# A change to a kernel

A Trainium2 kernel in raw Bass. Each change is traced through the code before it is run; then its result is given, and at the end why.

## The inputs

From the reference program:

~~~python
D_MODEL = 2048
BATCH = 1
SEQ = 256
DEPTH = 1
N_MIXERS = 2
HEAD_DIM = 128
GDN_QK_HEADS = D_MODEL // HEAD_DIM
GDN_V_HEADS = 2 * GDN_QK_HEADS
GDN_CONV = 4
GDN_CHUNK = 64
GDN_DQK = GDN_QK_HEADS * HEAD_DIM
GDN_DV = GDN_V_HEADS * HEAD_DIM
GDN_CONV_CH = 2 * GDN_DQK + GDN_DV
GDN_IN = GDN_CONV_CH + GDN_DV + 2 * GDN_V_HEADS
NSA_Q_HEADS = D_MODEL // HEAD_DIM
NSA_KV_HEADS = NSA_Q_HEADS // 4
NSA_GROUP = NSA_Q_HEADS // NSA_KV_HEADS
N_BRANCH = 3
CMP_LEN = 32
CMP_STRIDE = 16
SLC_LEN = 64
SLC_TOP = 16
WINDOW = 512
NSA_QBLOCK = 64
NSA_DQ = NSA_Q_HEADS * HEAD_DIM
NSA_DKV = NSA_KV_HEADS * HEAD_DIM
NSA_IN = NSA_DQ + 6 * NSA_DKV + NSA_Q_HEADS * N_BRANCH
_FF_RAW = -(-8 * D_MODEL // 3)
D_FF = -(-_FF_RAW // 256) * 256
ROPE_THETA = 10000.0
POS_OFFSET_MAX = 32768
LN_EPS = 1e-5
NORM_EPS = 1e-6
ALPHA_DN = (2 * DEPTH) ** 0.25
BETA_DN = (8 * DEPTH) ** -0.25
CHUNK = 64
CONV_WIDTH = D_MODEL
CONV_K = 3
SSM_WIDTH = D_MODEL // 2
SSM_GROUP = 16
SSM_STATE = 64
def setup_inputs(seed=0):
    out = dict(first_inputs(seed))
    for name, value in second_inputs(seed + 1).items():
        if name != "x":
            out[name + "_2"] = value
    return out
def setup_inputs(seed=0):
    import zlib
    import numpy as np
    out = dict(_drawn_inputs(seed))
    spreads = {}
    factors = {'mod_b': 4.884,
     'ln_b': 3.617,
     'gdn_norm_w': 3.353,
     'norm_g_2': 5.887,
     'a_re_2': 64.0,
     'a_im_2': 64.0,
     'log_dt_2': 64.0,
     'b_re_2': 64.0,
     'b_im_2': 64.0,
     'c_re_2': 64.0,
     'c_im_2': 64.0,
     'b_glu_2': 200.0,
     'final_g_2': 22.039,
     'd_skip_2': 4.817,
     'w_glu_2': 7.005,
     'w_out_b_2': 4.262}
    for name, (base, spread) in spreads.items():
        noise = np.random.default_rng([zlib.crc32(name.encode()), seed]).standard_normal(out[name].shape)
        drawn = base * np.exp(spread * noise) if base else spread * noise
        out[name] = __import__('jax').numpy.asarray(drawn.astype(out[name].dtype))
    for name, factor in factors.items():
        out[name] = (out[name] * factor).astype(out[name].dtype)
    return out
~~~

## The kernel

This version passes the check below. Parts that the changes do not touch are left out, as marked.

~~~python
import math
from contextlib import ExitStack
import concourse.bass as bass
import concourse.mybir as mybir
F32 = mybir.dt.float32
F32R = mybir.dt.float32r
ALU = mybir.AluOpType
ACT = mybir.ActivationFunctionType
P = 128
T = 256
TT = T // P
D = 2048
KD = D // P
# ... lines 14 to 16 left out
VH = 4
GQ, GK, GV, GZ, GB, GA = 0, 2048, 4096, 8192, 12288, 12320
FF = 5632
KF = FF // P
# ... lines 21 to 33 left out
PEO = order("ssq", "rows", "gram", "ktok", "vt1", *[f"{a}{s}" for s in LEVELS for a in ("x", "tx")],
# ... lines 35 to 51 left out
CK_FB = CK_FF + 16
CK_FD = CK_FB + 24 * (KF // 4 - 1)
CK_HYB = CK_FD + 8
# ... lines 55 to 112 left out
def build(nc, A, out):
    ctx = ExitStack()
    with ctx:
# ... lines 116 to 141 left out
        arena = sb("arena", [P, ARENA])
# ... lines 143 to 224 left out
        h_s = [over("hh", h_at, KD, T), over("hl", x_at, KD, T)]
        res = arena[:, A1:B1].rearrange("p (t n) -> p t n", t=TT)
        at[0] = 0
        hg_s = split("hg", 0, 4)
        take(8 * T)
        sg = take(4, T)
        hgt = take(4, T)
# ... lines 232 to 275 left out
        uT = take(8, T)
# ... lines 277 to 322 left out
        def fl(x):
            return x.rearrange("p a b -> p (a b)")
        def halves(bank):
            return bank[:].rearrange("p (t n) -> p t n", t=TT)
        pg = [ctx.enter_context(nc.psum_tensor(f"pg{i}", [P, 1024], F32)) for i in range(2)]
        pd = [ctx.enter_context(nc.psum_tensor(f"pd{i}", [P, 1024], F32)) for i in range(2)]
# ... lines 329 to 365 left out
        s_hg = sem("s_hg")
# ... lines 367 to 385 left out
        s_sg = sem("s_sg")
# ... lines 387 to 391 left out
        s_hm = sem("s_hm")
        s_ht = sem("s_ht")
        s_dn = sem("s_dn")
# ... lines 395 to 437 left out
        def chain(eng, own):
            n = [0]
            def link(ins):
                n[0] += 1
                ins.then_inc(own, 1)
                eng.wait_ge(own, n[0])
            def restart():
                eng.sem_clear(own)
                n[0] = 0
            return link, restart
# ... lines 448 to 459 left out
        def _(sp):
# ... lines 461 to 465 left out
            def gdn_load(g, c):
                sp.wait_ge(s_low, g * NCH + (c + 1))
                grp, kp = chunk_of(g, c)
                dst, k = wraw[c % 4], slice(2 * kp, 2 * kp + 2)
                if grp == 0:
                    sp.dma_start(dst[:, :, 0:256], w_in[:, k, bass.ds(g * 256 + GQ, 256)]).then_inc(s_w[c % 4], 16)
                    sp.dma_start(dst[:, :, 256:512], w_in[:, k, bass.ds(g * 256 + GK, 256)]).then_inc(s_w[c % 4], 16)
                else:
                    sp.dma_start(dst, w_in[:, k, bass.ds(g * 512 + (GV if grp == 1 else GZ), 512)]).then_inc(s_w[c % 4], 16)
# ... lines 475 to 487 left out
            for c in range(NCH):
                sp.wait_ge(s_low, NIT * NCH + (c + 1))
                g, k = c // 12, slice(2 * (c % 12), 2 * (c % 12) + 2)
# ... lines 491 to 495 left out
            def load(j, per, c, src):
# ... lines 497 to 499 left out
                sp.dma_start(wraw[c % 4], src).then_inc(s_w[c % 4], 16)
            def loads(j, per, c, w, first, n, cols=0):
                for t in range(n):
                    src = w[:, 2 * t:2 * t + 2, first:]
                    load(j, per, c + t, src[:, :, bass.ds(cols, 512)])
# ... lines 505 to 515 left out
            with sp.Fori(0, KF // 4 - 2) as j:
# ... lines 517 to 519 left out
            loads(0, 0, CK_FD - 24, w_gu, FF - 512, 8)
            loads(0, 0, CK_FD - 16, w_gu, 2 * FF - 512, 8)
            for i, (late, n) in enumerate(LAST_DOWN):
                for t in range(2):
                    k = KF - 8 + 4 * late + 2 * t
                    load(0, 0, CK_FD - 8 + 2 * i + t, w_down[:, k:k + 2, n * 512:(n + 1) * 512])
# ... lines 526 to 543 left out
            for i, (t, half) in enumerate(((0, 0), (0, 1), (1, 1))):
                sp.wait_ge(s_fin, i + 1)
                cols = slice(1024 * half, 1024 * half + 1024)
# ... lines 547 to 549 left out
        def _(pool):
            link, restart = chain(pool, s_gg)
# ... lines 552 to 559 left out
            def low(g, c):
                pool.wait_ge(s_hi, g * NCH + (c + 1))
                nc.gpsimd.tensor_tensor(wl[c % RING][:], wraw[c % 4], wh[c % RING][:].bitcast(F32), ALU.subtract)\
# ... lines 563 to 587 left out
            def batch(it, last=False):
                restart()
                rows = gparts[:].bitcast(F32).unsqueeze(1).broadcast_to([P, VH, P])
                pick = pick4[:, bass.ds(it * VH, VH)].unsqueeze(2).broadcast_to([P, VH, P])
                nc.gpsimd.tensor_tensor(rowm[:], rows, pick, ALU.mult).then_inc(s_g, 1)
# ... lines 593 to 622 left out
            restart()
# ... lines 624 to 647 left out
            def tables(j, q):
# ... lines 649 to 660 left out
                tt(c, c, ta, ALU.subtract)
                tt(s, s, tb_, ALU.add).then_inc(s_tab, 1)
            def row_load(dst, src, sem):
                pool.dma_start(dst, src.unsqueeze(0).broadcast_to([P, D])).then_inc(sem, 16)
            def chunk_low(c):
                pool.wait_ge(s_hc, c + 1)
                pool.wait_ge(s_lc, c + 4)
                nc.gpsimd.tensor_tensor(wl[c % 4][:], wraw[c % 4], wh[c % 4][:].bitcast(F32), ALU.subtract)\
# ... lines 669 to 676 left out
            def powers():
                cs, sn, ta, tb_ = (prm[:, n, :] for n in (14, 8, 10, 11))
                tt = nc.gpsimd.tensor_tensor
                for er, ei in (early_powers[0:2], early_powers[2:4]):
# ... lines 681 to 683 left out
                    while n < 16:
# ... lines 685 to 688 left out
                        link(tt(er[:, :, n:2 * n], t0, t1, ALU.subtract))
# ... lines 690 to 695 left out
                        link(tt(cs, cs, ta, ALU.subtract))
                        link(tt(sn, tb_, tb_, ALU.add))
                        n *= 2
            restart()
# ... lines 700 to 708 left out
            def turns(j):
                restart()
                for q in range(8):
                    if q % 4 == 0:
# ... lines 713 to 716 left out
                        nc.gpsimd.tensor_copy(ucur[i], uT[:, t, :].squeeze(1))
# ... lines 718 to 726 left out
        def _(pe):
            def tr(dst, src):
                n = src.shape[0]
                return nc.tensor.transpose(dst, src, ident[0:n, 0:n])
# ... lines 731 to 751 left out
            for t, n in enumerate(V_ROWS):
                dst = pd[0][:, 512 + t * P:512 + t * P + n] if t < 4 else pd[1][:, 512:512 + n]
                m = tr(dst, vstage[0:n, t, :])
# ... lines 755 to 777 left out
            def gchunk(g, c):
# ... lines 779 to 790 left out
                if grp == 2:
                    for t in range(TT):
                        for k in range(2):
                            for i, (x, w) in enumerate(((0, wh), (0, wl), (1, wh))):
                                m = nc.tensor.matmul(halves(bank)[:, t, :], h_s[x][:, 2 * kp + k, t * P:(t + 1) * P],
# ... lines 796 to 802 left out
                for n in range(4):
                    if c == 0 and not first_g and n % 2 == 0:
                        pe.wait_ge(s_zo, 2 * g - 1 + n // 2)
                    for k in range(2):
                        for i, (w, x) in enumerate(((wh, 0), (wh, 1), (wl, 0))):
                            m = nc.tensor.matmul(bank[:, n * T:(n + 1) * T], w[c % RING][:, k, n * P:(n + 1) * P],
                                                 h_s[x][:, 2 * kp + k, :], skip_group_check=True,
# ... lines 810 to 812 left out
            def ochunk(c):
# ... lines 814 to 819 left out
                for h in range(TT):
                    if c == 0:
                        pe.wait_ge(s_zo, 2 * NIT - 1 + h)
                    for k in range(2):
                        for i, (x, w) in enumerate(((0, wh), (0, wl), (1, wh))):
                            m = nc.tensor.matmul(halves(pg[g])[:, h, :], o_s[x][:, 2 * kp + k, h * P:(h + 1) * P],
# ... lines 826 to 834 left out
            def gate_sums(c):
                for k in range(4 * c, 4 * c + 4):
                    for i, (a, x) in enumerate(((0, 0), (0, 1), (1, 0))):
                        m = nc.tensor.matmul(pd[0][0:2 * NH, 512:512 + T], wb[a][:, k * 64:(k + 1) * 64], h_s[x][:, k, :],
# ... lines 839 to 859 left out
            def delta(it):
# ... lines 861 to 874 left out
                for n in range(2):
                    V(("qn", "qkn")[n])
                    r = slice(2 * NH * n, 2 * NH * (n + 1))
# ... lines 878 to 904 left out
                def u_block(b, n):
                    r = slice(64 * (n % 2), 64 * (n % 2) + 64)
# ... lines 907 to 915 left out
                def x_step(s):
# ... lines 917 to 920 left out
                    else:
                        for b, n in each_block():
                            r = slice(64 * b, 64 * b + 64)
# ... lines 924 to 930 left out
                for s in LEVELS:
# ... lines 932 to 935 left out
                    for b, n in each_block():
                        half, i = crossed(b, n)
                        r = slice(64 * half, 64 * half + 64)
# ... lines 939 to 942 left out
                    if s == 32:
                        for n in range(8):
                            for b in range(2):
                                r = slice(64 * b, 64 * b + 64)
# ... lines 947 to 956 left out
                for n in range(8):
                    r = slice(64 * (n % 2), 64 * (n % 2) + 64)
# ... lines 959 to 1039 left out
            def tchunk(j, per, c, bank, act, k0, first, last, halfway=None):
                pe.wait_ge(s_lc, j * per + (c + 5))
                s = c % 4
                for h in range(TT):
                    for k in range(2):
                        for i, (x, w) in enumerate(((0, wh), (0, wl), (1, wh))):
                            m = nc.tensor.matmul(halves(bank)[:, h, :], act[x][:, k0 + k, h * P:(h + 1) * P],
# ... lines 1047 to 1052 left out
            def two_last(c, bank, act, k0, halfway):
                for h in range(TT):
                    for t in range(2):
# ... lines 1056 to 1058 left out
                        for k in range(2):
                            for i, (x, w) in enumerate(((0, wh), (0, wl), (1, wh))):
                                m = nc.tensor.matmul(halves(bank)[:, h, :], act[x][:, k0 + 2 * t + k, h * P:(h + 1) * P],
# ... lines 1062 to 1067 left out
            def tgroup(j, per, c, bank, act, n, need=None):
                for t in range(n):
                    if need:
                        need(t)
                    tchunk(j, per, c + t, bank, act, 2 * t, t == 0, t == n - 1)
# ... lines 1073 to 1097 left out
                    pe.wait_ge(s_v, NIT * len(VO))
                    for i in range(2):
                        m = row_of(pd[i], 2 * KD + 8 * i)
                    m.then_inc(s_pp, 1)
                if t == 15:
                    pe.wait_ge(s_ap, 1)
                    pe.wait_ge(s_raw, 48)
                    pe.wait_ge(s_craw[1], 128)
                    pe.wait_ge(s_vx, 1)
                    for c in range(3):
                        m = tr(pd[0][:, c * PAIRS:(c + 1) * PAIRS], araw[0:PAIRS, c, :])
                    m.then_inc(s_pp, 1)
                    for c in range(8):
                        m = tr(pd[1][:, c * P:(c + 1) * P], craw[1][:, c, :])
                    m.then_inc(s_pp, 1)
                if t == 19:
                    pe.wait_ge(s_craw[0], 128)
                    pe.wait_ge(s_ap, 2)
                    for c in range(8):
                        m = tr(pd[0][:, c * P:(c + 1) * P], craw[0][:, c, :])
                    m.then_inc(s_pp, 1)
                if t == 22:
                    pe.wait_ge(s_acc, LATE + 8)
                    pe.wait_ge(s_ap, 4)
                    for q in range(4):
                        m = tr(pd[0][:, 512 + q * P:512 + (q + 1) * P], late_acc[:, q * P:(q + 1) * P])
                    m.then_inc(s_late, 1)
                if t == 37:
                    pe.wait_ge(s_vp, 1)
                    pe.wait_ge(s_ap, 4)
                    for i in range(2):
                        for c in range(8):
                            m = tr(pd[i][:, c * P:(c + 1) * P],
                                   bbar[i][:, 4 * c:4 * c + 4, :].rearrange("p a b -> p (a b)"))
                    m.then_inc(s_pp, 1)
            def flip(n, p, src, bank):
                pe.wait_ge(s_xn, 5 * n + p + 1)
                for k in range(*PIECES[p]):
                    for h in range(TT):
                        m = tr(bank[:, k % 4 * T + h * P:k % 4 * T + (h + 1) * P], src[:, h, k * P:(k + 1) * P])
                m.then_inc(s_tr, 1)
            pe.wait_ge(s_ap, 7)
            pe.wait_ge(s_ev, 3)
            row_of(pg[0], 5 * KD).then_inc(s_pp, 1)
            row_of(pd[1], 5 * KD + 8).then_inc(s_pp, 1)
            flip(0, 0, res, pd[0])
            flip(0, 1, res, pd[0])
            flip(0, 2, res, pg[1])
            def normed(n, t, src, bank):
                if t == 2:
                    pe.wait_ge(s_ap, 9)
                    flip(n, 3, src, bank)
                if t == 4:
                    pe.wait_ge(s_hx, 5 * n + 2)
                    flip(n, 4, src, pd[0])
                pe.wait_ge(s_hn, 8 * n + t + 1)
            def down(j, per, c, it):
                pe.wait_ge(s_hg, it + 1)
                for n in range(4):
                    pe.wait_ge(s_dn, it * 4 + (n + 1))
                    for t in range(2):
                        tchunk(j, per, c + 2 * n + t, pd[n % 2], hg_s, 2 * t, t == 0, t == 1)
            def last_downs(it):
                for i, (late, n) in enumerate(LAST_DOWN):
                    if n == 0:
                        pe.wait_ge(s_hg, it + late + 1)
                    if not late:
                        pe.wait_ge(s_dn, it * 4 + (n + 1))
                    if i == 7:
                        two_last(CK_FD + 6, pd[1], h_s, 0, s_mid)
                    else:
                        for t in range(2):
                            tchunk(0, 0, CK_FD - 8 + 2 * i + t, pd[n % 2], (hg_s, h_s)[late], 2 * t,
                                   late == 0 and t == 0, late == 1 and t == 1)
                    if i == 0:
                        hidden_flip(it + 1, pg[0])
            def hidden_flip(it, bank):
                pe.wait_ge(s_hm, it + 1)
                for k in range(4):
# ... lines 1177 to 1191 stand in the diff
                gate_and_up(j, 24, CK_FB, j)
                down(j, 24, CK_FB + 16, j)
            gate_and_up(0, 0, CK_FD - 24, KF // 4 - 2)
            last_downs(KF // 4 - 2)
            flip(1, 0, xs, pd[0])
            flip(1, 1, xs, pd[0])
            flip(1, 2, xs, pg[1])
            def inverse_rows():
                pe.wait_ge(s_rs, 3 * TT)
                for t in range(TT):
                    m = nc.tensor.matmul(pd[0][:, t * P:(t + 1) * P], rs[:, TT + t:TT + t + 1].broadcast_to([P, P]),
                                         ident[:], start=True, stop=True)
                m.then_inc(s_rr, 1)
            def state_in(j, q):
                pe.wait_ge(s_cur, j * 2 + (q // 4 + 1))
                pe.wait_ge(s_h, j * 8 + (q + 2))
                for c in range(2):
                    for p in (q, q + 1):
                        r = slice(32 * (p % 4), 32 * (p % 4) + 32)
                        m = nc.tensor.matmul(pd[0][:, (p % 2) * 512 + c * T:(p % 2) * 512 + (c + 1) * T],
                                             bcur[q // 4][r, c, :], ucur[q // 4][r, :], start=True, stop=True)
                        if c == 1:
                            m.then_inc(s_xp, 1)
            def state_out(j, q):
                pe.wait_ge(s_h, j * 8 + (q + 4))
                if q % 4 == 0:
                    pe.wait_ge(s_yt, j * 2 + (q // 4 + 1))
                for c in range(2):
                    for p in (q, q + 1):
                        r = slice(32 * (p % 4), 32 * (p % 4) + 32)
                        m = nc.tensor.matmul(pd[1][r, (q // 4) * 512:(q // 4) * 512 + T], bcur[q // 4][:, 2 + c, r],
                                             hst[p % 2][:, c, :], start=(c == 0), stop=(c == 1))
                        if c == 1:
                            m.then_inc(s_yp, 1)
            def first_state():
                pe.wait_ge(s_rb, 1)
                state_in(0, 0)
            pe.sem_inc(s_yp, 8)
            group(0, 16, CK_HYB, pg[0], h_s, 8, lambda t: normed(1, t, xs, pd[1]))
            group(0, 16, CK_HYB + 8, pg[1], h_s, 8, lambda t: inverse_rows() if t == 5 else None)
            pe.wait_ge(s_ut, 1)
            group(1, 16, CK_HYB, pg[0], h_s, 8, lambda t: first_state() if t == 4 else None)
            pe.wait_ge(s_uz, 1)
            group(1, 16, CK_HYB + 8, pg[1], h_s, 8)
            def flip_tokens(src):
                for k in range(4):
                    for h in range(TT):
                        m = tr(pg[1][:, k * T + h * P:k * T + (h + 1) * P], halves(fl(src))[:, h, k * P:(k + 1) * P])
                return m
            def value_flip(j):
                pe.wait_ge(s_vo, j + 1)
                flip_tokens(cgb).then_inc(s_vf, 1)
            def gate_flip(j):
                pe.wait_ge(s_bg, j + 1)
                flip_tokens(szb).then_inc(s_bf, 1)
            pe.wait_ge(s_ut, 2)
            for j in range(4):
                for t in range(32):
                    if t == 0:
                        pe.wait_ge(s_za, j + 1)
                    if t == 8:
                        pe.wait_ge(s_ya, j + 1)
                    if t == 16:
                        pe.wait_ge(s_cg, j + 1)
                    if t == 24:
                        pe.wait_ge(s_co, j + 1)
                    if j == 0 and t < 8:
                        pe.wait_ge(s_hn, 17 + t // 2)
                    if j == 0 and t == 8:
                        pe.wait_ge(s_uz, 2)
                    tchunk(j, 32, CK_MIX + t, pg[(t // 8) % 2], h_s, 2 * (t % 8), t % 8 == 0, t % 8 == 7)
                    unit = 4 * j + t // 8
                    if t % 8 == 1:
                        state_out(j, t // 4)
                        if unit < 15:
                            state_in((unit + 1) // 4, 2 * ((unit + 1) % 4))
                    if t == 1 and j > 0:
                        gate_flip(j - 1)
                    if t == 17:
                        value_flip(j)
            pe.wait_ge(s_za, 5)
            tgroup(0, 0, CK_GA, pg[0], h_s, 8, lambda t: gate_flip(3) if t == 2 else None)
# ... lines 1274 to 1277 left out
            def tail(j, per, c, n, last=False, first=False):
                pe.wait_ge(s_gb, n + 1)
                tgroup(j, per, c, pd[1], h_s, 8)
                pe.wait_ge(s_m, n + 1)
                tgroup(j, per, c + 8, pd[0], ya_s, 8, (lambda t: pe.wait_ge(s_yal, t // 2 + 1)) if first else None)
# ... lines 1283 to 1286 left out
                tgroup(j, per, c + 16, pg[1], yg_s, 4)
                if not last:
                    pe.wait_ge(s_gate, n + 1)
                    tgroup(j, per, c + 20, pg[0], h_s, 8, lambda t: mixed_flip(n) if t == 2 else None)
            def mixed_flip(n):
                pe.wait_ge(s_mx, n + 1)
                for k in range(4):
                    for h in range(TT):
                        m = tr(pg[1][:, k * T + h * P:k * T + (h + 1) * P], halves(fl(mt))[:, h, k * P:(k + 1) * P])
# ... lines 1296 to 1316 left out
        def _(act):
            link, restart = chain(act, s_aa)
            a = nc.scalar.activation
            act.dma_start(cstage, A["c"][0].rearrange("(r c) -> r c", c=P)).then_inc(s_c, 16)
            with nc.allow_non_contiguous_dma("small vectors"):
                rows = []
                def vrow(col, src):
                    n = src.shape[0]
                    tile, r = col // P, col % P
                    assert r + n <= P
                    rows.append((vstage[r:r + n, tile, :], src))
# ... lines 1328 to 1341 left out
                assert len(rows) == N_VEC
                for dst, src in rows:
                    act.dma_start(dst, src).then_inc(s_vec, 16)
# ... lines 1345 to 1367 left out
            def h_high(c):
                act.wait_ge(s_h1, c + 1)
                a(h_s[0][:, 4 * c:4 * c + 4, :].rearrange("p a b -> p (a b)"),
# ... lines 1371 to 1407 left out
            def z_out(g, half):
# ... lines 1409 to 1413 left out
                cut = slice(512 * half, 512 * half + 512)
# ... lines 1415 to 1425 left out
            def delta(it, more):
# ... lines 1427 to 1432 left out
                restart()
# ... lines 1434 to 1463 left out
                for s in LEVELS:
                    if s < 32:
                        cross(s)
                    else:
                        PEw("u32")
                        for b in range(2):
                            r = slice(64 * b, 64 * b + 64)
# ... lines 1471 to 1561 left out
            def stream(j, per, c, n, events={}):
                for t in range(n):
                    if not (isinstance(j, int) and c + t + AHEAD >= CK_END):
                        high(j, per, c + t + AHEAD)
                    if t in events:
                        events[t]()
            def used(j, per, c):
                act.wait_ge(s_ck, j * per + (c + 5))
            def o_high(i):
                k = slice(4 * i, 4 * i + 4)
                a(fl(o_s[0][:, k, :]), fl(oT[:, k, :]), ACT.Copy).then_inc(s_oh, 1)
# ... lines 1573 to 1586 left out
            def prep0():
                act.wait_ge(s_pp, 2)
                a(fl(prm[:, 0:3, :]), pd[0][:, 0:3 * PAIRS], ACT.Copy).then_inc(s_ap, 1)
# ... lines 1590 to 1603 left out
            stream(0, 0, 0, CK_FF, {3: ga1_out, 15: prep0, 19: prep1, 24: prep2, 38: prep3})
# ... lines 1605 to 1617 left out
            restart()
# ... lines 1619 to 1622 left out
            first_banks, first_tmp = (pd[0], pd[0], pg[1], pd[1], pd[0]), (sg, hgt)
# ... lines 1624 to 1628 left out
            def gates(j, per, c, it):
                used(j, per, c)
                if not isinstance(it, int):
                    act.wait_ge(s_hm, it)
                a(fl(sg), pg[0][:], ACT.Silu).then_inc(s_sg, 1)
            stream(0, 0, CK_FF, 16, {1: lambda: lift(0, 3, first_tmp, first_banks[3], g1, b1),
                                     3: lambda: lift(0, 4, first_tmp, first_banks[4], g1, b1),
                                     7: lambda: gates(0, 0, CK_FF + 7, 0)})
            with act.Fori(0, KF // 4 - 1) as j:
                stream(j, 24, CK_FB, 24, {7: lambda: gates(j, 24, CK_FB + 7, j + 1)})
            stream(0, 0, CK_FD, 8)
            nc.scalar.preload_act_table_set("natural_log_exp_and_others")
            restart()
# ... lines 1642 to 1660 left out
            def out_zb(j):
                act.wait_ge(s_zr, j + 1)
                act.wait_ge(s_pw, 1)
                a(fl(zb[:, 4 * j:4 * j + 4, :]), pg[1][:], ACT.Silu).then_inc(s_uz, 1)
            def again_high(c):
                act.wait_ge(s_hu, c + 1)
                used(1, 16, CK_HYB + 9 + 2 * c)
                a(fl(h_s[0][:, 4 * c:4 * c + 4, :]), fl(hq[c]), ACT.Copy).then_inc(s_hv, 1)
            stream(0, 16, CK_HYB, 16, {1: lambda: lift(1, 3, hq, second_banks[3], g2n, b2n),
# ... lines 1670 to 1672 left out
            stream(1, 16, CK_HYB, 16, {**{10 + 2 * c: (lambda c=c: again_high(c)) for c in range(3)},
                                       15: lambda: (out_zb(1), again_high(3))})
            def out_v(j):
                used(j, 32, CK_MIX + 7)
                a(fl(cgb), pg[0][:], ACT.Copy).then_inc(s_cg, 1)
# ... lines 1678 to 1684 left out
            def out_za(j):
                used(j, 32, CK_MIX + 23)
                a(fl(szb), pg[0][:], ACT.Silu).then_inc(s_za, 1)
            with act.Fori(0, 4) as j:
                stream(j, 32, CK_MIX, 32, {7: lambda: out_v(j), 18: lambda: last_tap(j), 23: lambda: out_za(j)})
            def gelu():
                act.wait_ge(s_yt, 10)
                a(fl(yb), fl(yb), ACT.Gelu_apprx_tanh).then_inc(s_gel, 1)
            def out_ga(j, per, c):
# ... lines 1694 to 1696 left out
                a(fl(gat), pg[0][:], ACT.Sigmoid).then_inc(s_gate, 1)
            def out_gb(j, per, c, n):
                used(j, per, c)
                act.wait_ge(s_ms, n + 1)
                a(fl(gbt), pd[1][:], ACT.Sigmoid).then_inc(s_gb, 1)
# ... lines 1702 to 1708 left out
            def ya_high(c):
                act.wait_ge(s_yg, 2)
                a(fl(ya_s[0][:, 4 * c:4 * c + 4, :]), fl(yaT[:, 4 * c:4 * c + 4, :]), ACT.Copy).then_inc(s_yah, 1)
            stream(0, 0, CK_GA, 8, {0: gelu, 7: lambda: out_ga(0, 0, CK_GA + 7)})
            stream(0, 0, CK_GLU, 8, {3: lambda: out_glu(0), 7: lambda: out_glu(1)})
            stream(0, 0, CK_TAIL, 28, {**{t: (lambda t=t: ya_high(t)) for t in range(4)},
                                       7: lambda: out_gb(0, 0, CK_TAIL + 7, 0),
                                       27: lambda: (act.wait_ge(s_m, 2), out_ga(0, 0, CK_TAIL + 27))})
            with act.Fori(1, 3) as j:
                stream(j, 28, CK_TAIL, 28, {7: lambda: out_gb(j, 28, CK_TAIL + 7, j),
                                            27: lambda: out_ga(j, 28, CK_TAIL + 27)})
            stream(0, 0, CK_LAST, 20, {7: lambda: out_gb(0, 0, CK_LAST + 7, 3)})
# ... lines 1721 to 1734 left out
            restart()
            stream(0, 0, CK_O, 32, {8 * g + 12: (lambda g=g: squares_o(g)) for g in range(3)})
# ... lines 1737 to 1744 left out
        def _(dve):
            v = nc.vector
            link, restart = chain(dve, s_vv)
# ... lines 1748 to 1763 left out
            def hidden_low(c):
                dve.wait_ge(s_h2, c + 1)
                x4, h4, l4 = (b[:, 4 * c:4 * c + 4, :].rearrange("p a b -> p (a b)") for b in (xT, h_s[0], h_s[1]))
                v.tensor_tensor(l4, x4, h4.bitcast(F32), ALU.subtract).then_inc(s_h3, 1)
            def first_low(n):
                dve.wait_ge(s_hi, n + 1)
                v.tensor_tensor(wl[n % RING][:], wraw[n % 4], wh[n % RING][:].bitcast(F32), ALU.subtract)\
                    .then_inc(s_low, 1)
            spare = pd[0][:, 512:1024]
            def mod_half(base, t, half, held=()):
                if half == 0:
                    dve.wait_ge(s_mw[t % 2], base * 8 + (16 * (t // 2 + 1) - 8 * 32))
                for k in range(2 * half, 2 * half + 2):
                    kk = (t % 4) * 4 + k
                    kept = acc[:, (t // 4) % 2, :]
                    src, dst = (spare if kk in held else kept), (spare if kk + 1 in held else kept)
                    if kk == 0:
                        m = v.tensor_scalar(dst, mw[t % 2][:, k, :], condt[:, kk:kk + 1], None, ALU.mult)
                    else:
                        m = stt(out=dst, in0=mw[t % 2][:, k, :], scalar=condt[:, kk:kk + 1], in1=src,
# ... lines 1784 to 1802 left out
            def gate_weights():
                dve.wait_ge(s_wb1, 1)
                for w in range(2):
                    m = v.tensor_tensor(gate_cols(wb[1][:], w), gate_cols(wba, 1 - w), gate_cols(wb[0][:].bitcast(F32), w),
                                        ALU.subtract)
# ... lines 1808 to 1813 left out
            restart()
# ... lines 1815 to 1873 left out
            for c in range(TT):
                at0 = 2 * NH * c
                m = v.tensor_tensor(gparts[at0 + NH:at0 + 2 * NH], gx[0:NH, 3, c * P:(c + 1) * P],
                                    gparts[at0:at0 + NH].bitcast(F32), ALU.subtract)
# ... lines 1878 to 1886 left out
            def delta(it, mods):
# ... lines 1888 to 1891 left out
                restart()
# ... lines 1893 to 1896 left out
                PEw("rows")
                for c in range(TT):
                    for h in range(VH):
                        n = c * VH + h
                        m = stt(out=dTb[:, n, :], in0=pd[0][:, n * P:(n + 1) * P], scalar=tkc[:, c, h:h + 1], in1=mneg[:],
                                op0=ALU.subtract, op1=ALU.min)
# ... lines 1903 to 1913 left out
                for b in range(2):
                    r = slice(64 * b, 64 * b + 64)
# ... lines 1916 to 1925 left out
                done(v.tensor_tensor(Us, identc.unsqueeze(1).broadcast_to([P, 8, 64]), Us, ALU.subtract))
# ... lines 1927 to 1929 left out
                for s in LEVELS:
# ... lines 1931 to 1935 left out
                    done(v.tensor_tensor(heads(Tc), heads(Tc), by_n(compact(pd[1])), ALU.subtract))
# ... lines 1937 to 1988 left out
            def o_low(i):
                dve.wait_ge(s_oh, i + 1)
                k = slice(4 * i, 4 * i + 4)
                v.tensor_tensor(fl(o_s[1][:, k, :]), fl(oT[:, k, :]), fl(o_s[0][:, k, :]).bitcast(F32),
                                ALU.subtract).then_inc(s_os, 1)
# ... lines 1994 to 2020 left out
            def low(j, per, c):
                dve.wait_ge(s_hc, j * per + (c + 1))
                v.tensor_tensor(wl[c % 4][:], wraw[c % 4], wh[c % 4][:].bitcast(F32), ALU.subtract).then_inc(s_lc, 1)
            def stream(j, per, c, n, events={}):
                for t in range(n):
                    if not (isinstance(j, int) and c + t + AHEAD >= CK_END):
                        low(j, per, c + t + AHEAD)
                    if t in events:
                        events[t]()
# ... lines 2030 to 2048 left out
            def factors():
                restart()
# ... lines 2051 to 2058 left out
                restart()
            def wide(row, g):
                return row[:, 512 * g:512 * (g + 1)].unsqueeze(1).broadcast_to([P, TT, 512])
            def scaled(g, bank, row):
                link(v.tensor_tensor(halves(bank), halves(bank), wide(row, g), ALU.mult))
# ... lines 2064 to 2069 left out
            def normalise(dst, p):
                k0, k1 = PIECES[p]
                cut = slice(P * k0, P * k1)
                for t in range(TT):
                    m = v.tensor_scalar(dst[:, t, cut], res[:, t, cut], mv[:, t, 0:1], rs[:, t:t + 1], ALU.subtract,
                                        ALU.mult)
                m.then_inc(s_xn, 1)
            def parts(dst, k, src):
                link(v.tensor_copy(fl(dst[0][:, k, :]), fl(src)))
                return v.tensor_tensor(fl(dst[1][:, k, :]), fl(src), fl(dst[0][:, k, :]).bitcast(F32), ALU.subtract)
            def split_up(n, p, tmp, k0, k1):
                dve.wait_ge(s_hx, 5 * n + p + 1)
                c = k0 // 4
                parts(h_s, slice(k0, k1), tmp[c % len(tmp)][:, k0 - 4 * c:k1 - 4 * c, :]).then_inc(s_hn, (k1 - k0) // 2)
# ... lines 2084 to 2091 left out
            def exp(o, x):
                yield link(ts(tA, x, -104.0, 89.0, ALU.max, ALU.min))
                yield link(ts(tB, tA, 1.0 / math.log(2.0), MAGIC, ALU.mult, ALU.add))
                yield link(ts(tB, tB, MAGIC, None, ALU.subtract))
# ... lines 2096 to 2103 left out
            def angles():
# ... lines 2105 to 2110 left out
                yield link(ts(tB, tB, MAGIC, None, ALU.subtract))
# ... lines 2112 to 2115 left out
            def inputs():
# ... lines 2117 to 2132 left out
                yield mul(tD, tA, aim)
                yield link(tt(tC, tC, tD, ALU.subtract))
                yield mul(r, tC, den)
                wide = lambda x: x.unsqueeze(2).broadcast_to([P, PAIRS, 32])
                yield mul(bbar[0], braw[0], wide(xr))
                yield mul(bbar[1], braw[1], wide(r))
                yield link(tt(bbar[0], bbar[0], bbar[1], ALU.subtract))
                yield mul(bbar[1], braw[1], wide(xr))
                yield mul(braw[0], braw[0], wide(r))
                tt(bbar[1], bbar[1], braw[0], ALU.add).then_inc(s_vp, 1)
            def advance(gen, n):
                for _ in range(n):
                    next(gen, None)
            angle_steps, input_steps = angles(), inputs()
            def beside(t):
                if t == 3:
                    factors()
                if t in LATE_AT:
                    late_half(LATE_AT[t])
                if t == 24:
                    dve.wait_ge(s_late, 1)
                    link(v.tensor_reduce(modt[:, 92:96], pd[0][:, 512:1024].rearrange("p (q t) -> p q t", t=P),
                                         mybir.AxisListType.X, ALU.add))
                    link(v.tensor_tensor(modt[:, 92:96], modt[:, 92:96], vc[:, V_MODB + 92:V_MODB + 96], ALU.add))
                if t == 13:
                    log_steps()
                elif 16 <= t < 24:
                    advance(angle_steps, 7)
                elif t == 24:
                    advance(angle_steps, 1000)
                elif 25 <= t < 37:
                    advance(input_steps, 4)
                elif t == 37:
                    advance(input_steps, 1000)
                g, _, last = out_chunk(t)
                if last:
                    used(0, 0, t)
                    if g == 0:
                        dve.wait_ge(s_ap, 1)
                        dve.wait_ge(s_res, 16)
                    scaled(g, pg[g % 2], ga1_row)
                    part = res[:, :, 512 * g:512 * (g + 1)]
                    stt(out=part, in0=part, scalar=ALPHA, in1=halves(pg[g % 2]), op0=ALU.mult, op1=ALU.add)\
                        .then_inc(s_ev, 1)
                    dve.wait_ge(s_ev, g + 1)
                    stats(g)
            stream(0, 0, 0, CK_FF - 2, {t: (lambda t=t: beside(t)) for t in range(CK_FF - 2)})
            for t in range(TT):
                if t == 0:
                    dve.wait_ge(s_mid, 1)
                else:
                    used(0, 0, CK_FF - 1)
                bank, part = halves(pg[1])[:, t, :], res[:, t, 1536:2048]
                link(v.tensor_tensor(bank, bank, ga1_row[:, 1536:2048], ALU.mult))
                stt(out=part, in0=part, scalar=ALPHA, in1=bank, op0=ALU.mult, op1=ALU.add).then_inc(s_ev, 1)
                dve.wait_ge(s_ev, 4 + t)
                stats_last(t)
            dve.wait_ge(s_rs, TT)
            for p in range(3):
                normalise(res, p)
            first_tmp = (sg, hgt)
            split_up(0, 0, first_tmp, 0, 2)
            split_up(0, 1, first_tmp, 2, 4)
            normalise(res, 3)
            dve.wait_ge(s_lc, CK_FF + 6)
            low(0, 0, CK_FF - 1 + AHEAD)
            split_up(0, 2, first_tmp, 4, 6)
            def first_rest():
                split_up(0, 2, first_tmp, 6, 8)
                normalise(res, 4)
            def carry(c):
                if c == 0:
                    dve.wait_ge(s_tr, 5)
                    dve.wait_ge(s_bc, 32)
                part = res[:, :, 512 * c:512 * (c + 1)]
                link(stt(out=part, in0=part, scalar=ALPHA, in1=wide(g_row, c), op0=ALU.mult, op1=ALU.mult))
                link(stt(out=part, in0=wide(b_row, c), scalar=ALPHA, in1=part, op0=ALU.mult, op1=ALU.add))
            def hidden(j, per, c, it):
                restart()
# ... lines 2212 to 2223 stand in the diff
                part = res[:, :, 512 * n:512 * (n + 1)]
                v.tensor_tensor(part, part, halves(pd[n % 2]), ALU.add).then_inc(s_dn, 1)
            stream(0, 0, CK_FF, 16, {0: first_rest, 1: lambda: split_up(0, 3, first_tmp, 8, 12),
                                     3: lambda: split_up(0, 4, first_tmp, 12, 16),
                                     **{5 + 3 * c: (lambda c=c: carry(c)) for c in range(4)},
# ... lines 2229 to 2236 stand in the diff
            def down_last(n):
# ... lines 2238 to 2246 stand in the diff
            for t in range(TT):
                if t == 0:
                    dve.wait_ge(s_mid, 2)
                else:
                    used(0, 0, CK_FD + 7)
                bank, part = halves(pd[1])[:, t, :], res[:, t, 1536:2048]
                link(v.tensor_tensor(bank, bank, ga2_row[:, 1536:2048], ALU.mult))
                v.tensor_tensor(part, part, bank, ALU.add).then_inc(s_dn, 1)
                dve.wait_ge(s_dn, 2 + KF - 4 + t)
                stats_last(t)
            dve.wait_ge(s_rs, 2 * TT)
            for p in range(3):
                normalise(xs, p)
            split_up(1, 0, hq, 0, 2)
            split_up(1, 1, hq, 2, 4)
            normalise(xs, 3)
            split_up(1, 2, hq, 4, 6)
            low(0, 0, CK_FD + 7 + AHEAD)
            split_up(1, 2, hq, 6, 8)
            dve.wait_ge(s_bd, 32)
            def x2_step(n):
                t, i = n // 4, n // 2 % 2
                part, cut = res[:, t, 1024 * i:1024 * (i + 1)], slice(1024 * i, 1024 * (i + 1))
                if n % 2 == 0:
                    link(stt(out=part, in0=part, scalar=mv[:, t, 0:1], in1=g2_row[:, cut], op0=ALU.subtract,
                             op1=ALU.mult))
                else:
                    stt(out=part, in0=part, scalar=rs[:, t:t + 1], in1=b2_row[:, cut], op0=ALU.mult, op1=ALU.add)\
                        .then_inc(s_x2, 1)
            dve.sem_inc(s_h, 2)
            dve.sem_inc(s_yt, 2)
            for sem in (s_ya, s_m, s_ms):
                dve.sem_inc(sem, 1)
            def each_row():
                return rbc.unsqueeze(1).broadcast_to([P, 4, T])
            def quarter(bank):
                return bank[:].rearrange("p (a b) -> p a b", a=4)
            def out_u(j):
                used(j, 16, CK_HYB + 7)
                dve.wait_ge(s_rb, 1)
                v.tensor_tensor(uT[:, 4 * j:4 * j + 4, :], quarter(pg[0]), each_row(), ALU.mult).then_inc(s_ut, 1)
            def out_zb(j):
                used(j, 16, CK_HYB + 15)
                v.tensor_tensor(quarter(pg[1]), quarter(pg[1]), each_row(), ALU.mult).then_inc(s_zr, 1)
            def again(c):
                v.tensor_tensor(hq[c], hq[c], each_row(), ALU.mult).then_inc(s_hu, 1)
            def again_low(c):
                k = slice(4 * c, 4 * c + 4)
                dve.wait_ge(s_hu, c + 1)
                dve.wait_ge(s_hv, c + 1)
                v.tensor_tensor(fl(h_s[1][:, k, :]), fl(hq[c]), fl(h_s[0][:, k, :]).bitcast(F32), ALU.subtract)\
                    .then_inc(s_hn, 1)
            def turn_in(j, q):
                dve.wait_ge(s_h, j * 8 + (q + 2))
                dve.wait_ge(s_xp, j * 8 + (q + 1))
                dve.wait_ge(s_tab, j * 8 + (q + 2))
                turn = tabs[q % 2][:].unsqueeze(2).broadcast_to([P, 2, 2, T])
                x = pd[0][:, (q % 2) * 512:(q % 2 + 1) * 512].rearrange("p (a b) -> p a b", a=2)
                twice = lambda y: y.unsqueeze(1).broadcast_to([P, 2, 2, T])
                tt = v.tensor_tensor
                link(tt(p12, twice(x), turn, ALU.mult))
                tt(p1[:, 0, :], p1[:, 0, :], p2[:, 1, :], ALU.add)
                link(tt(p1[:, 1, :], p1[:, 1, :], p2[:, 0, :], ALU.subtract))
            def turn_out(j, q):
                turn = tabs[q % 2][:].unsqueeze(2).broadcast_to([P, 2, 2, T])
                twice = lambda y: y.unsqueeze(1).broadcast_to([P, 2, 2, T])
                tt = v.tensor_tensor
                dec = rdec[:, bass.ds(j * 8 + q, 1)].broadcast_to([P, T])
                for i in range(2):
                    m = v.tensor_tensor_scan(gst[:, i, :], dec, p1[:, i, :], 0.0, ALU.mult, ALU.add)
                link(m)
                link(tt(p12, twice(gst), turn, ALU.mult))
                dve.wait_ge(s_yp, j * 8 + (q + 7))
                h = hst[q % 2]
                tt(h[:, 0, :], p1[:, 0, :], p2[:, 1, :], ALU.subtract)
                tt(h[:, 1, :], p1[:, 1, :], p2[:, 0, :], ALU.add).then_inc(s_h, 1)
            def hybrid(n):
                if n == 0:
                    normalise(xs, 4)
# ... lines 2326 to 2343 left out
            for j in range(2):
                stream(j, 16, CK_HYB, 16, {t: (lambda n=16 * j + t: hybrid(n)) for t in range(16)})
# ... lines 2346 to 2351 left out
            def out_cg(j):
                used(j, 32, CK_MIX + 15)
                dve.wait_ge(s_cg, j + 1)
                v.tensor_tensor(fl(cgb), fl(cgb), pg[1][:], ALU.mult).then_inc(s_vo, 1)
# ... lines 2356 to 2365 left out
            def out_bg(j):
                used(j, 32, CK_MIX + 31)
                dve.wait_ge(s_za, j + 2)
                v.tensor_tensor(fl(szb), fl(szb), pg[1][:], ALU.mult).then_inc(s_bg, 1)
            def out_ya(j):
                dve.wait_ge(s_bf, j + 1)
                dve.wait_ge(s_co, j + 1)
                v.tensor_tensor(fl(yaT[:, j * 4:j * 4 + 4, :]), fl(cvb), pg[1][:], ALU.mult).then_inc(s_ya, 1)
# ... lines 2374 to 2394 left out
            for j in range(4):
                restart()
                stream(j, 32, CK_MIX, 32, {
                    t: (lambda t=t: mixing(j, t)) for t in range(32)})
            def gelu_parts():
                restart()
                dve.wait_ge(s_gel, 1)
                dve.wait_ge(s_ya, 5)
                parts(yb_s, slice(0, 8), yb).then_inc(s_yl, 1)
            def gated(i):
                k = slice(4 * i, 4 * i + 4)
                dve.wait_ge(s_glu, i + 1)
                link(v.tensor_tensor(fl(glu[:, k, :]), fl(glu[:, k, :]), fl(yb[:, k, :]), ALU.mult))
                link(v.tensor_tensor(fl(glu[:, k, :]), fl(glu[:, k, :]), fl(zb[:, k, :]), ALU.mult))
                parts(yg_s, k, glu[:, k, :]).then_inc(s_yg, 1)
            def ya_low(c):
                dve.wait_ge(s_yah, c + 1)
                k = slice(4 * c, 4 * c + 4)
                v.tensor_tensor(fl(ya_s[1][:, k, :]), fl(yaT[:, k, :]), fl(ya_s[0][:, k, :]).bitcast(F32), ALU.subtract)\
                    .then_inc(s_yal, 1)
            def out_a(j, per, c, n):
# ... lines 2416 to 2418 left out
                v.tensor_tensor(fl(mt), fl(gat), pd[0][:], ALU.mult).then_inc(s_m, 1)
            def out_b(j, per, c, n):
                restart()
# ... lines 2422 to 2424 left out
                link(v.tensor_tensor(fl(gbt), fl(gbt), pg[1][:], ALU.mult))
                v.tensor_tensor(fl(mt), fl(mt), fl(gbt), ALU.add).then_inc(s_mx, 1)
            def mixed_parts(n):
                restart()
                dve.wait_ge(s_mf, n + 1)
                k = bass.ds(n * 4, 4)
                link(v.tensor_copy(fl(m_s[0][:, k, :]), pg[1][:]))
                v.tensor_tensor(fl(m_s[1][:, k, :]), pg[1][:], fl(m_s[0][:, k, :]).bitcast(F32), ALU.subtract)\
                    .then_inc(s_ms, 1)
            stream(0, 0, CK_GA, 8, {3: lambda: out_ya(3), 4: gelu_parts})
            stream(0, 0, CK_GLU, 8, {4: lambda: gated(0), 7: lambda: gated(1)})
            def tail(j, per, c, n, count, more={}):
                stream(j, per, c, count, {15: lambda: out_a(j, per, c + 15, n), 19: lambda: out_b(j, per, c + 19, n),
# ... lines 2438 to 2442 left out
            def out_o(g):
                used(0, 0, CK_O + 8 * g + 7)
                part = res[:, :, 512 * g:512 * (g + 1)]
                v.tensor_tensor(part, part, halves(pd[g % 2]), ALU.add).then_inc(s_x3, 1)
# ... lines 2447 to 2451 left out
            stream(0, 0, CK_O, 32, {2: lambda: mixed_parts(3), **{8 * g + 7: (lambda g=g: out_o(g)) for g in range(3)},
                                    **{8 * g + 14: (lambda g=g: weigh(g)) for g in range(3)}})
            for t in range(TT):
# ... lines 2455 to 2458 left out
                v.tensor_tensor(res[:, t, 1536:2048], res[:, t, 1536:2048], halves(pd[1])[:, t, :], ALU.add).then_inc(s_x3, 1)
# ... lines 2460 to 2462 left out
            for t in range(TT):
                dve.wait_ge(s_rs, 7 + t)
                if t == 0:
                    scaled_out(0, slice(0, 1024)).then_inc(s_fin, 1)
                scaled_out(t, slice(1024, 1536))
# ... lines 2468 to 2487 left out
~~~

## The check

Each version is built for the chip and then run in the instruction-level simulator with its race detector on. The run must end, and the outputs must be finite and agree with the reference within bounds. A version can fail by a data race, a semaphore race, a deadlock, NaN or inf, wrong values, a read of memory that it has not written, or a refusal by the build. The simulator fills memory that was never written with NaN and refuses most reads of bytes that still belong to an earlier tile.

## Change 1, to the kernel above

~~~diff
--- before.py
+++ after.py
@@ -1177,15 +1177,11 @@
                     for h in range(TT):
                         m = tr(bank[:, k * T + h * P:k * T + (h + 1) * P], halves(fl(hgt))[:, h, k * P:(k + 1) * P])
                 m.then_inc(s_ht, 1)
-            def gate_chunk(j, t):
-                if t == 3:
-                    pe.wait_ge(s_dn, j * 4 + 1)
-                    hidden_flip(j, pd[0])
             tgroup(0, 0, CK_FF, pg[0], h_s, 8, lambda t: normed(0, t, res, pd[1]))
             tgroup(0, 0, CK_FF + 8, pg[1], h_s, 8)
             def gate_and_up(j, per, c, it):
                 pe.wait_ge(s_sg, it + 1)
-                tgroup(j, per, c, pg[0], h_s, 8, lambda t: gate_chunk(it, t))
+                tgroup(j, per, c, pg[0], h_s, 8)
                 pe.wait_ge(s_hm, it + 1)
                 tgroup(j, per, c + 8, pg[1], h_s, 8)
             with pe.Fori(0, KF // 4 - 2) as j:
@@ -2212,12 +2208,25 @@
                 used(j, per, c)
                 dve.wait_ge(s_sg, it + 1)
                 v.tensor_tensor(fl(hgt), fl(sg), pg[1][:], ALU.mult).then_inc(s_hm, 1)
-            def hidden_parts(it, bank=pd[0], dst=hg_s):
+            hidden_t = uT[:, 0:4, :]
+            def hidden_turn(i):
+                if i == 3:
+                    restart()
+                r = slice(32 * i, 32 * i + 32)
+                rows = halves(fl(hgt))[r].rearrange("p t (k c) -> p t k c", c=P)
+                for q in range(4):
+                    c = slice(32 * q, 32 * q + 32)
+                    m = v.transpose(hidden_t[c].rearrange("p k (t n) -> p t k n", t=TT)[:, :, :, r], rows[:, :, :, c])
+                if i == 3:
+                    link(m)
+            def hidden_parts(src, dst):
+                link(v.tensor_copy(fl(dst[0][:, 0:4, :]), src))
+                v.tensor_tensor(fl(dst[1][:, 0:4, :]), src, fl(dst[0][:, 0:4, :]).bitcast(F32), ALU.subtract)\
+                    .then_inc(s_hg, 1)
+            def hidden_last():
                 restart()
-                dve.wait_ge(s_ht, it + 1)
-                link(v.tensor_copy(fl(dst[0][:, 0:4, :]), bank[:]))
-                v.tensor_tensor(fl(dst[1][:, 0:4, :]), bank[:], fl(dst[0][:, 0:4, :]).bitcast(F32), ALU.subtract)\
-                    .then_inc(s_hg, 1)
+                dve.wait_ge(s_ht, 1)
+                hidden_parts(pg[0][:], h_s)
             def down(j, per, c, n):
                 used(j, per, c)
                 scaled(n, pd[n % 2], ga2_row)
@@ -2229,8 +2238,10 @@
                                      15: lambda: hidden(0, 0, CK_FF + 15, 0)})
             dve.sem_inc(s_dn, 2)
             dve.wait_ge(s_ap, 9)
+            hidden_turns = {**{i: (lambda i=i: hidden_turn(i)) for i in range(4)},
+                            4: lambda: hidden_parts(fl(hidden_t), hg_s)}
             def ffn_events(j, per, c, it):
-                return {3: lambda: hidden_parts(it), 15: lambda: hidden(j, per, c + 15, it + 1),
+                return {**hidden_turns, 15: lambda: hidden(j, per, c + 15, it + 1),
                         **{17 + 2 * n: (lambda n=n: down(j, per, c + 17 + 2 * n, n)) for n in range(4)}}
             with dve.Fori(0, KF // 4 - 2) as j:
                 stream(j, 24, CK_FB, 24, ffn_events(j, 24, CK_FB, j))
@@ -2238,9 +2249,9 @@
                 down(0, 0, (CK_FD - 3, CK_FD - 1, CK_FD + 3)[n], n)
                 dve.wait_ge(s_dn, 2 + KF - 8 + n + 1)
                 stats(n)
-            stream(0, 0, CK_FD - 24, 24, {3: lambda: hidden_parts(KF // 4 - 2),
+            stream(0, 0, CK_FD - 24, 24, {**hidden_turns,
                                           15: lambda: hidden(0, 0, CK_FD - 9, KF // 4 - 1),
-                                          18: lambda: hidden_parts(KF // 4 - 1, pg[0], h_s),
+                                          18: hidden_last,
                                           21: lambda: down_last(0), 23: lambda: down_last(1)})
             stream(0, 0, CK_FD, 7, {3: lambda: down_last(2)})
             restart()
~~~

### Trace

1. The hunks in order.
- PE: `gate_chunk` goes, and with it a wait on `s_dn`, a flip of `hgt` into `pd[0]` and a `s_ht` increment per block. `gate_and_up` runs its gate group without a callback.
- DVE: the new `hidden_t = uT[:, 0:4, :]` and `hidden_turn(i)` make four 32-row `v.transpose` calls per i, from `hgt` into `hidden_t`. `hidden_parts(src, dst)` loses its wait on `s_ht`. `hidden_last` takes the last block from `pg[0]` into `h_s` after `s_ht >= 1`.
- DVE events: turns at t = 0 to 3 and parts at t = 4 replace the parts at t = 3, in the loop and in the last stream. `hidden_last` sits at 18.

2. Do the transposes index correctly? `halves(fl(hgt))[r]` is [32, 2, 512], and the rearrange gives [32, t, k, 128], cut to [32, 2, 4, 32] at features 32q. The output `hidden_t[c]` is [32, 4, 256], rearranged to [32, t, k, 128] and cut at tokens `r`. Element (token 32i+a of half t, feature 128k+32q+b) goes to partition 32q+b, column k, position 128t+32i+a. The PE flip writes `bank[:, k * T + h * P ...]`, which is the same layout. For i = 0, q = 3, rows 0-31 land in partitions 96-127; for i = 3, q = 0, rows 96-127 land in partitions 0-31. The 16 calls cover all of `hidden_t`, so nothing unwritten is read at t = 4.

3. Is the operand legal? The vector-engine page of the Trainium skill allows only 32×32 blocks for a DVE transpose into SBUF. Every inner run is 32 long on 32 partitions starting at a multiple of 32, in SBUF on both sides. For a 4-byte element the Trainium skill does not say anything that forbids it. There is one input, so the two-quadrant hang rule has no first party here.

4. Do the bytes of `uT` hold something live? `uT` is taken from the arena, and its printed writer, `out_u`, runs after the FFN. The offsets in lines 232 to 275 are left out, so an overlap with a live buffer cannot be decided from the printed lines.

5. The semaphore `s_ht`: in the old code it counted one per block. Now the only printed flip of `hgt` on PE is `hidden_flip(it + 1, pg[0])` in `last_downs`, so the count is 1 and `dve.wait_ge(s_ht, 1)` matches it. That flip waits `s_hm >= it + 2`, which is the last block's count. PE reaches it after two gate-side down chunks that need `s_hg >= KF // 4 - 1`, given at t = 4 of the last stream, ahead of event 18. No cycle appears.

6. Does `pd[0]` lose an order? `down` waits `s_dn` at `it * 4 + (n + 1)` itself. With `dve.sem_inc(s_dn, 2)`, trip 0 passes n = 0 and n = 1 at 2. The earlier reader of `pd[0]`, ACT's lift of piece 4, is followed by `split_up(0, 4, ...)`, whose `s_hn` count PE awaits in `normed`. The removed wait on `s_dn` guarded only the removed flip.

7. Can `hidden_parts` overwrite `hg_s` while PE still reads it? The old wait on `s_ht` ordered this. In a middle trip DVE's event 23 is `down(j, per, c + 23, 3)`, whose `used` waits for the last down chunk of that trip. The next trip's parts at t = 4 come later on DVE, after that wait. The block stays safe without `s_ht`.

8. Does the count of `link` survive the loop? In the body `restart()` at i = 3 precedes the first link, then link(m) waits 1 and the copy in parts waits 2. `hidden` restarts at 15 and the `scaled` links follow. At the head of trip 1 the last links have been waited for, so the clear meets no pending increment. The four-turn output is ordered before the copy, because `link(m)` waits for the last transpose and the earlier ones precede it on the strict FIFO of DVE.

9. Who orders the read of `hgt` in `hidden_turn(0)` after its write? The writer is DVE itself: `v.tensor_tensor(fl(hgt), fl(sg), pg[1][:], ALU.mult).then_inc(s_hm, 1)`. `hidden_turn(0)` holds no wait: `restart` and `link` are both under `i == 3`. The vector-engine page of the Trainium skill warns that a same-engine read after write is not made safe by the engine's drain, and that the vendor's compiler treats it as needing a semaphore.

10. Middle trip: after `hidden` at 15 come the events 17 to 23. Each runs `scaled`, with `link(v.tensor_tensor(halves(bank), ...))`, which waits for a later DVE instruction to complete. That closes the write of `hgt` before the next trip's turn at t = 0. The last stream enters after such a trip, so it is covered too.

11. First trip: block 0 is written by `15: lambda: hidden(0, 0, CK_FF + 15, 0)`, the last event of its stream. What follows is `dve.sem_inc(s_dn, 2)`, `dve.wait_ge(s_ap, 9)`, the loop entry, `low` with its wait on `s_hc`, and then the first transpose of `hgt`. There is no `link` and no wait on `s_hm` here. `s_ap` reaches 9 before this: PE needs it in `normed` at t = 2 of the CK_FF gate group, ahead of the up chunks that `hidden` awaits.

12. Could the `s_hc` wait carry the order indirectly? From `dve.wait_ge(s_lc, CK_FF + 6)` against `low(0, 0, CK_FF - 1 + AHEAD)`, with PE's `c + 5` meaning chunk c is ready, AHEAD comes out as 3. The wait is thus for chunk CK_FB + 3. Its slot belonged to chunk CK_FB - 1 = CK_FF + 15, whose low part was made before `hidden`, and whose PE use is what `hidden` itself waits on. Nothing in that path requires `s_hm`. The printed waiters of `s_hm >= 1` are PE before the up group and ACT at its event 7, both later. The body of `high` is left out, but no printed line lets it depend on `s_hm`.

13. Is one intervening `low` enough? The skill measured that one intervening DVE op removed the stale read, which concerns timing and is not a semaphore order. The kernel's own style waits regardless of what stands between: `again_low` waits `s_hu`, which DVE itself raised, and `stats(g)` is preceded by `dve.wait_ge(s_ev, g + 1)`. The read at trip 0 remains unordered with the write, on every schedule.

14. Weighing: layout, counts, `pd[0]` and `hg_s` hold. The arena place of `uT` is undecided. The fault met first is the first-trip transpose of `hgt` straight after DVE's own multiply, with no wait on `s_hm` or on `s_vv` between them. The forecast is a data race on `hgt` between two vector instructions. The remaining doubt is whether the detector takes DVE's in-order queue, with one instruction between, as order.

Verdict before the run: it fails with a data race (chance of passing: 27 in 100).

### Result

The version failed with a data race.

~~~text
RaceCondition: Single-core race (core 0)
READ(arena) without proper synchronization with prior op WRITE(arena) which is DVE instruction #1149, but this READ is only synchronized with DVE instructions through #1147.
Prior Instruction I-19480 : DVE TensorTensor wait:S[s_sg]>=1 out=[dt.float32@arena_set+3072:[[31900, 128], [1, 1024]]] in=[dt.float32@arena_set+2048:[[31900, 128], [1, 1024]], dt.float32@pg1_set:[[1024, 128], [1, 1024]]] op=AluOpType.mult  update:S[s_hm]++1
Current Instruction I-19494 : DVE StreamTranspose out=[dt.float32@arena_set+16384:[[31900, 32], [128, 2], [256, 4], [1, 32]]] in=[dt.float32@arena_set+3072:[[31900, 32], [128, 8], [1, 32]]] 
~~~

## Trying a fix

Steps 9 and 11 of the trace found this. Writer #1149 is the `s_hm` multiply into `hgt` at arena 3072; the reader, I-19494, is the first transpose of `hidden_turn(0)`, synchronised only through #1147. A repair can supply `s_hm >= 1` before trip 0; by step 10, later trips already have that order.

~~~diff
--- before.py
+++ after.py
@@ -2239,4 +2239,5 @@
             dve.sem_inc(s_dn, 2)
             dve.wait_ge(s_ap, 9)
+            dve.wait_ge(s_hm, 1)
             hidden_turns = {**{i: (lambda i=i: hidden_turn(i)) for i in range(4)},
                             4: lambda: hidden_parts(fl(hidden_t), hg_s)}
~~~

DVE waits for its own first multiply before the loop. That increment is already issued, so no cycle arises, and the next one comes from DVE after the wait, so the count cannot race. Later trips rely on the awaited `scaled` links. The risk left is what the first race hid: the bytes of `uT` at arena 16384 may still be in use, since most of the arena layout is not printed. A pass is more likely than not. Chance of passing: 76 in 100.

The patched version passed the check.

The pass confirms that the missing order was the one before trip 0. The patch, not run on a chip, cures the fault with a single wait and keeps all of the change. Later trips still rest on the awaited `scaled` links; a counted wait on `s_hm` at i == 0 of `hidden_turn` would not depend on them.

## Why change 1 failed

DVE's queue is not an order for its own read after write: the checker takes none from it, and the vector-engine page agrees that the drain after each op does not secure such a read. Before the change PE read `hgt` after `pe.wait_ge(s_hm, it + 1)`, and DVE read `pd[0]` after `s_ht`.

The page also measured that one intervening DVE op removed the stale read, and a `low` stands here, so harm on a chip is unsettled (not run).

The trace in hindsight. The forecast was right. Steps 9, 11 and 13 decide it.

Step 14 is false in "straight after DVE's own multiply": one `low` lies between, as step 11 lists.

Recounted and correct: AHEAD is 3, `CK_FB + 3` reuses the slot of `CK_FF + 15`, and `hidden_flip` awaits `s_hm` at KF // 4 = 11.

The result settles that the checker does not take DVE's queue as order. In the simulator, the pass of the patched version also clears the doubt about `uT` in step 4 and the counts in steps 5 to 8, and it bears out step 10, since the patch adds no wait to the later trips.

Step 5 rested on the unprinted `LAST_DOWN`, step 7 on DVE's unprinted `used`, and step 12 on the unprinted `high`.

To carry over. When a change moves a buffer's reader from another engine to the engine that writes it, check that before the first read, on the first trip too, that engine has an explicit drain or a wait on a semaphore raised by that write, by a later compute instruction of that engine, or by another engine after its own wait for one of these.
